# A change to a kernel

A Trainium2 kernel in raw Bass. Each change is traced through the code before it is run; then its result is given, and at the end why.

## The inputs

From the reference program:

~~~python
D_MODEL = 1024
BATCH = 1
SEQ = 512
DEPTH = 1
CHUNK = 64
D_MIX = D_MODEL
D_A = D_MIX // 2
D_B = D_MIX - D_A
H_A = 8
DH_A = D_A // H_A
H_B = 8
DH_B = D_B // H_B
SGU_BLOCK = 128
Q_BLOCK = 128
D_FF = 2816
N_SUB = 3
OFF_Z_A = 0
OFF_Q = 2 * D_A
OFF_K = OFF_Q + D_B
OFF_V = OFF_K + D_B
OFF_F = OFF_V + D_B
N_IN = OFF_F + H_B
EPS = 1e-6
NEG_INF = -1e30
_first_inputs = first_inputs
_narrow_inputs = first_inputs
D_MIX_2 = D_MODEL
D_RWKV = D_MIX_2 // 2
D_CONV = D_MIX_2 - D_RWKV
HEAD_SIZE = 64
N_HEADS = D_RWKV // HEAD_SIZE
LORA_W = 64
LORA_A = 64
LORA_G = 128
CONV_WIDTH = 31
D_SHIFT = 3 * D_RWKV + LORA_W + LORA_A + LORA_G
D_IN = D_SHIFT + 2 * D_CONV
RMS_EPS = 1e-6
GN_EPS = 64e-5
LN_EPS = 1e-5
DECAY_SCALE = math.exp(-0.5)
_first_inputs_2 = second_inputs
_narrow_inputs_2 = second_inputs
DEPTH_3 = 2
ROPE_THETA = 10000.0
A_HEADS = D_MODEL // 128
A_HEAD_DIM = 64
D_A_3 = A_HEADS * A_HEAD_DIM
IDX_HEADS = 8
IDX_DIM = 32
TOPK_MAX = 256
B_HEADS = D_MODEL // 256
def setup_inputs(seed=0):
    out = dict(first_inputs(seed))
    for name, value in second_inputs(seed + 1).items():
        if name != "x":
            out[name + "_2"] = value
    for name, value in third_inputs(seed + 2).items():
        if name != "x":
            out[name + "_3"] = value
    return out
def setup_inputs(seed=0):
    import zlib
    import numpy as np
    out = dict(_drawn_inputs(seed))
    spreads = {}
    factors = {'ffn1_norm_post_2': 2.754,
     'g_mix_3': 8.0,
     'lam_q1_3': 8.0,
     'lam_k1_3': 8.0,
     'lam_q2_3': 8.0,
     'lam_k2_3': 8.0,
     'g_subln_3': 25.296,
     'g_ffn_3': 8.0,
     'g_final_3': 8.881}
    for name, (base, spread) in spreads.items():
        noise = np.random.default_rng([zlib.crc32(name.encode()), seed]).standard_normal(out[name].shape)
        drawn = base * np.exp(spread * noise) if base else spread * noise
        out[name] = jnp.asarray(drawn.astype(out[name].dtype))
    for name, factor in factors.items():
        out[name] = (out[name] * factor).astype(out[name].dtype)
    return out
~~~

## The kernel

This version passes the check below. Parts that the changes do not touch are left out, as marked.

~~~python
from contextlib import ExitStack
import numpy as np
import concourse.bass as bass
from concourse import mybir
F32 = mybir.dt.float32
F32R = mybir.dt.float32r
BF16 = mybir.dt.bfloat16
ACT = mybir.ActivationFunctionType
ALU = mybir.AluOpType
AX = mybir.AxisListType.X
P = 128
S = 512
D = 1024
KD = D // P
FF = 2816
KF = FF // P
NT = S // P
# ... lines 18 to 26 left out
EPS = 1e-6
# ... lines 28 to 33 left out
    def add(self, name, k=1):
        self.n[name] = self.n.get(name, 0) + k
        return self.n[name]
class Chain:
    def __init__(self, eng, sem):
        self.eng, self.sem, self.n = eng, sem, 0
# ... lines 40 to 76 left out
def build_program(nc, T, plan):
# ... lines 78 to 81 left out
    with ctx:
# ... lines 83 to 86 left out
        A = sb("A", [P, KF, S])
        R = sb("R", [P, S])
        R0 = sb("R0", [P, S])
        V = sb("V", [P, S])
# ... lines 91 to 93 left out
        ONES = sb("ONES", [P, P])
# ... lines 95 to 99 left out
        with nc.sbuf_tensor("HH", [P, KD, S], F32R) as HH, nc.sbuf_tensor("HL", [P, KD, S], F32R) as HL, \
             nc.sbuf_tensor("AH", [P, 2, 2, S], F32R) as AH, nc.sbuf_tensor("AL", [P, 2, 2, S], F32R) as AL:
            pass
        G = sb("G", [P, 24, S])
        Y, SQ = A[:, 0:KD, :], A[:, KD:2 * KD, :]
        PS = [ctx.enter_context(nc.psum_tensor(f"PS{b}", [P, S], F32)) for b in range(8)]
        cols, cn = T["cols"], T["cncols"]
        sems = {}
        def sem(name):
            if name not in sems:
                sems[name] = ctx.enter_context(nc.semaphore(name))
            return sems[name]
# ... lines 112 to 132 left out
        hh_done, hl_done, out_done = sem("hh_done"), sem("hl_done"), sem("out_done")
# ... lines 134 to 168 left out
        PT = G[:, 5:10, :].rearrange("p a s -> p (a s)").rearrange("p (b n) -> p b n", b=2)
# ... lines 170 to 174 left out
        p_ready, pt_done, pt_evac, pv_done, pv_evac = (sem(n) for n in ("p_ready", "pt_done", "pt_evac", "pv_done", "pv_evac"))
        proj_evac, consts_ready = sem("proj_evac"), sem("consts_ready")
        IDENT = const("ident")
        def two_halves(x):
            return x.rearrange("p a s -> p (a s)").rearrange("p (b n) -> p b n", b=2)
# ... lines 180 to 190 left out
        def turned_to(pair, k):
            if not pair["two"]:
                return PT[:, 1, (0, 512, 1024)[k]:(512, 1024, 1280)[k]], slice(0, (512, 512, 256)[k])
            if k == 4:
                return PT[:, :, 1024:1280], slice(0, 512)
            return PT[:, k // 2, k % 2 * 512:k % 2 * 512 + 512], slice(0, 512)
        def turn_plan(pairs, beside):
            slots = []
            for n in range(len(pairs) + 1):
                for m, ks in ((n - 1, (3, 4)), (n, (0, 1, 2))):
                    slots += [("turn", m, k) for k in ks if 0 <= m < len(pairs) and k < len(turn_groups(pairs[m]))]
                slots += [("beside", n, x) for x in beside.get(n, ())]
            turns = [x for x in slots if x[0] == "turn"]
            last = {n: max(x for x, y in enumerate(turns) if y[1] == n) for n in range(len(pairs))}
            return slots, turns, last
# ... lines 206 to 212 stand in the diff
            def product(pair, x, i):
                rows = slice(64 * x, 64 * x + 64)
                nc.tensor.matmul(score_bank(x, i), pair["q"](i)[rows], pair["k"]((i + 1) * P)[rows], start=True, stop=False)
            def additions(pair, x, i):
# ... lines 217 to 221 left out
            def scores(n, part):
                if not 0 <= n < len(pairs):
                    return
                pair, g = pairs[n], g0 + n
                if part == 0:
                    before_scores(n)
# ... lines 228 to 239 left out
            def other_half(n):
                if 0 <= n < len(pairs):
                    pe.wait_ge(half_scored, g0 + n + 1)
                    product(pairs[n], 1, 1)
                    additions(pairs[n], 1, 1).then_inc(scores_done, 1)
            def free_bank(key):
# ... lines 246 to 250 left out
                return turn_bank(t, slots, key)
            def turn(n, k):
                if ("turn", n, k) not in slots:
                    return
                pair, g = pairs[n], g0 + n
# ... lines 256 to 259 left out
                bank = free_bank(("turn", n, k))
                for x, b, at in turn_groups(pair)[k]:
                    for i in range(b, NT):
                        c = at + (i - b) * P
                        last = nc.tensor.transpose(bank[:, c:c + P], probs(pair, g, x, i)[:, b * P:(b + 1) * P], IDENT)
                last.then_inc(pt_done, 1)
                released.append((pt_evac, e0 + turns.index(("turn", n, k)) + 1))
            def attend(n):
                if not 0 <= n < len(pairs):
                    return
                before_attend(n)
                pair, g = pairs[n], g0 + n
                if g >= 1:
                    pe.wait_ge(pv_evac, g)
                heads = (0, 1) if pair["two"] else (1,)
                needs = {0: 2, 1: 3, 2: 4} if pair["two"] else {0: 0, 1: 1, 2: 2}
                for a, b in enumerate((0, 1, 3, 2)):
                    if b in needs:
                        pe.wait_ge(pt_evac, e0 + turns.index(("turn", n, needs[b])) + 1)
                    for x in heads:
                        rows = slice(64 * x, 64 * x + 64) if pair["two"] else slice(0, P)
                        last = nc.tensor.matmul(PS[BANK_O][rows, b * P:S], pair["v"](x, b),
                                                PT[:, x, K_AT[b]:K_AT[b] + S - b * P], start=a == 0, stop=a == NT - 1)
                last.then_inc(pv_done, 1)
            for n in range(-1, len(pairs) + 1):
                other_half(n)
                scores(n + 1, 0)
# ... lines 287 to 292 stand in the diff
                    turn(n, k)
                for x in beside.get(n, ()):
                    released.append(add(free_bank(("beside", n, x)), x))
# ... lines 296 to 302 stand in the diff
                if not 0 <= n < len(pairs):
                    return
                pair, g = pairs[n], g0 + n
                act.wait_ge(neg_ready, 3 * g + part + 1)
                if part == 0 and n >= 2:
                    act.wait_ge(pt_done, e0 + last_turn[n - 2] + 1)
                elif part == 0 and e0:
                    act.wait_ge(pt_done, e0)
                for i in PARTS[part]:
                    for x in range(2):
                        c = STAT_AT[i][x]
                        last = nc.scalar.activation(probs(pair, g, x, i), score_bank(x, i), ACT.Exp,
                                                    bias=ATT[:, g % 2, 1, c:c + 1], scale=pair["scale"],
                                                    accum_out=ATT[:, g % 2, 2, c:c + 1])
                last.then_inc(exp_done, 1)
            def copy_turned(n, k):
                if ("turn", n, k) not in slots:
                    return
                e = e0 + turns.index(("turn", n, k))
                act.wait_ge(pt_done, e + 1)
                if k == 0 and g0 + n >= 1:
                    act.wait_ge(pv_done, g0 + n)
                to, cols_ = turned_to(pairs[n], k)
                src = turn_bank(t, slots, ("turn", n, k))[:, cols_]
                if len(to.shape) == 3:
                    src = src.rearrange("p (b n) -> p b n", b=2)
                nc.scalar.activation(to, src, ACT.Copy).then_inc(pt_evac, 1)
            for n in range(-1, len(pairs) + 1):
                copy_turned(n - 1, 3)
# ... lines 332 to 337 stand in the diff
                between(n)
            t.add("pairs", len(pairs))
            t.add("slots", len(slots))
            t.add("turns_done", len(turns))
        def dve_attention(dve, t, pairs, chain, beside={}, between=lambda n: None, meanwhile=lambda n: None):
            g0 = t("pairs")
            slots, turns, _ = turn_plan(pairs, beside)
            def maxima(n, part):
                if not 0 <= n < len(pairs):
                    return
                pair, g = pairs[n], g0 + n
# ... lines 349 to 354 left out
                nc.vector.tensor_scalar(ATT[:, g % 2, 1, PART_STATS[part]], ATT[:, g % 2, 0, PART_STATS[part]], -pair["scale"],
                                        None, ALU.mult).then_inc(neg_ready, 1)
            def weigh(n, part):
                if not 0 <= n < len(pairs):
                    return
                pair, g = pairs[n], g0 + n
# ... lines 361 to 378 left out
            def copy_out(n):
                if 0 <= n < len(pairs):
                    dve.wait_ge(pv_done, g0 + n + 1)
                    nc.vector.tensor_copy(pairs[n]["dest"], PS[BANK_O][:]).then_inc(pv_evac, 1)
# ... lines 383 to 394 left out
            t.add("turns_done", len(turns))
            dve.wait_ge(pv_evac, t("pairs"))
        def pe_bank(pe, t, j):
            if j >= 8:
                pe.wait_ge(proj_evac, t("proj") + j - 7)
            return j % 8
        TOKEN_BLOCKS = 3
        def pe_token_unit(pe, t, h, w, u, banks, free=lambda i: None, order=range(NT)):
            h["unit_arrives"](w + u)
            wh, wl = (x[:, (w + u) % 2, :].rearrange("p (k c) -> p k c", k=4) for x in (WH, WL))
            for n, i in enumerate(order):
                if u == 0:
                    free(i)
                for k in range(4):
                    kk = 4 * u + k
                    last = h["mm3"](PS[banks[i]][:], HH[:, kk, i * P:(i + 1) * P], HL[:, kk, i * P:(i + 1) * P],
                                    wh[:, k, :], wl[:, k, :], kk == 0, kk == KD - 1)
                if u == 1 and n < TOKEN_BLOCKS:
                    last.then_inc(token_done, 1)
            last.then_inc(w_used, 1)
            if u == 1:
                t.add("tokens", TOKEN_BLOCKS)
        def act_token_blocks(act, t, used, evacuate, order=range(NT)):
            tokens = t.add("tokens", TOKEN_BLOCKS) - TOKEN_BLOCKS
            for n, i in enumerate(order):
                if n < TOKEN_BLOCKS:
                    act.wait_ge(token_done, tokens + n + 1)
                else:
                    act.wait_ge(w_used, used)
                evacuate(i)
        U1, V1, Q1 = E[:, 0:4, :], E[:, 4:8, :], E[:, 9:13, :]
        PB1 = [two_halves(G[:, 0:5, :]), two_halves(E[:, 4:9, :])]
        K1, VA1, YB1 = A[:, 4:8, :], G[:, 16:20, :], G[:, 12:16, :]
        WT1, YA1 = A[:, 16:18, :].rearrange("p a (h i) -> p (a h) i", i=P), A[:, 18:22, :]
# ... lines 429 to 435 stand in the diff
            sem(n) for n in ("ln_var", "v_normed", "sgu_done", "ya_ready", "lf_done", "nc_ready", "ya_sq"))
        sgu_read = sem("sgu_read")
        def pairs_fox():
            def pair(m):
                def added(x, i):
                    rows = slice(64 * x, 64 * x + 64)
                    pick = PICK[rows, 2 * m + x:2 * m + x + 1].to_broadcast([64, P])
                    return [(pick, NCR[rows, 0:(i + 1) * P], 0), (IDB[:], MKC[:], i * P)]
                return dict(two=True, q=lambda i: Q1[:, m, i * P:(i + 1) * P], k=lambda w: K1[:, m, 0:w], added=added, scale=1.0,
# ... lines 445 to 454 left out
        def pe_mix1(pe, t, sub, h):
# ... lines 456 to 465 left out
            proj0 = t("proj")
            def gating_unit():
                pe.wait_ge(v_normed, 1)
                pe.wait_ge(wt_masked, 1)
                pe.wait_ge(proj_evac, proj0 + 17)
# ... lines 471 to 491 left out
            pe.wait_ge(proj_evac, proj0 + 18)
            h["norm"](4)
            pe.wait_ge(proj_evac, t.add("proj", j))
# ... lines 495 to 498 left out
            pe_attention(pe, t, pairs_fox(), before_turns=lambda: pe.wait_ge(r_done, t("norms")), before_attend=sums_before)
            h["norm"](4, bank=PS[1], part=(2, 3))
            t.add("w", 11)
        def act_mix1(act, t, sub, h):
# ... lines 503 to 507 left out
            nc.scalar.activation(F2, F1, ACT.Abs).then_inc(proj_evac, 1)
            split(w + 2)
            for n in (1, 2):
                done(n)
                for c in range(2):
                    m = 2 * (n - 1) + c
                    nc.scalar.activation(U1[:, m, :], PS[(1 + m) % 8][:], ACT.Gelu_apprx_tanh).then_inc(proj_evac, 1)
# ... lines 515 to 517 left out
            act_token_blocks(act, t, w + 5, lambda i: nc.scalar.activation(
                V1[:, i, :], PS[(5 + i) % 8][:], ACT.Gelu_apprx_tanh).then_inc(proj_evac, 1))
            split(w + 6)
            for n in (5, 6):
                done(n)
                for c in range(2):
                    m = 2 * (n - 5) + c
                    nc.scalar.activation(Q1[:, m, :], PS[(9 + m) % 8][:], ACT.Copy, scale=0.125).then_inc(proj_evac, 1)
                split(w + n + 2)
                if n == 5:
# ... lines 528 to 530 left out
                    nc.scalar.activation(ST1[:, :, 8], ST1[:, :, 8], ACT.Exp, scale=-0.5).then_inc(ln_r0, 1)
                    chain(nc.scalar.activation(F2, F2, ACT.Exp, scale=-1.0))
                    nc.scalar.activation(F2, F2, ACT.Ln, bias=1.0).then_inc(lf_done, 1)
            for n in (7, 8):
                done(n)
                for c in range(2):
                    m = 2 * (n - 7) + c
                    nc.scalar.activation(K1[:, m, :], PS[(13 + m) % 8][:], ACT.Copy).then_inc(proj_evac, 1)
# ... lines 539 to 541 left out
            for m in range(4):
                act.wait_ge(ya_ready, m + 1)
                nc.scalar.activation(SQ[:, m, :], YA1[:, m, :], ACT.Square).then_inc(sq_done, 1)
            act_token_blocks(act, t, w + 11, lambda i: nc.scalar.activation(
                VA1[:, i, :], PS[(17 + i) % 8][:], ACT.Copy).then_inc(proj_evac, 1), (3, 0, 1, 2))
# ... lines 547 to 549 left out
            def square(m):
                act.wait_ge(pv_evac, m + 1)
                nc.scalar.activation(SQ[:, m, :], YB1[:, m, :], ACT.Square).then_inc(sq_done, 1)
# ... lines 553 to 558 left out
        def dve_mix1(dve, t, sub, h):
# ... lines 560 to 565 left out
            for i in range(NT):
                dve.wait_ge(proj_evac, base + 6 + i)
# ... lines 568 to 570 left out
            nc.vector.tensor_scalar(ST1[:, :, 7], ST1[:, :, 7], EPS, None, ALU.add).then_inc(ln_var, 1)
            split(w + 7)
            v_, r0_, tmp = ST1[:, :, 7], ST1[:, :, 8], ST1[:, :, 10]
# ... lines 574 to 601 left out
            for m in range(4):
                dve.wait_ge(sgu_done, m + 1)
                ya = YA1[:, m, :].rearrange("p (n i) -> p n i", n=NT)
                bias = SGB[:, m * P:(m + 1) * P].unsqueeze(1).to_broadcast([P, NT, P])
# ... lines 606 to 608 left out
            t.add("proj", 21)
            h["rsqrt"](4)
            dve.wait_ge(ya_ready, 4)
            lo = h["low"](Y, order=K_ORDER["mix1"])
            def gated(n):
                if n == 0:
                    split(w + 12)
                if n in (0, 1):
                    for m in (2 * n, 2 * n + 1):
                        nc.vector.scalar_tensor_tensor(Y[:, m, :], YA1[:, m, :], col("gnorm_a", m), R[:], ALU.mult, ALU.mult)\
                            .then_inc(t_ready, 1)
                if n == 4:
                    lo(2)
                    lo(3)
            dve_attention(dve, t, pairs_fox(), chain, between=gated)
            lo(0)
            lo(1)
            h["rsqrt"](4, bank=PS[1])
            for m in range(4):
                nc.vector.scalar_tensor_tensor(Y[:, 4 + m, :], YB1[:, m, :], col("gnorm_b", m), R[:], ALU.mult, ALU.mult)\
                    .then_inc(t_ready, 1)
                if m >= 1:
                    lo(3 + m)
            lo(7)
# ... lines 633 to 644 stand in the diff
        W3 = sb("W3", [P, NT, 8])
        M8 = sb("M8", [P, 8])
        GLU_LAST = sb("GLU_LAST", [P, S + 30])
        LAM = sb("LAM", [P, 8])
        IW3 = A[0:8, 19, :]
# ... lines 650 to 656 stand in the diff
        lam_in, lam_sum, lam_exp = sem("lam_in"), sem("lam_sum"), sem("lam_exp")
        TOPK = 128
        MARK = -3.0e38
        LAM_INIT = [0.8 - 0.6 * float(np.exp(-0.3 * layer)) for layer in range(2)]
        N_PROJ3 = 28
        ROPED = [(0, 0, 32, IK3)] + [(1, c, 32, IQ3[:, c, :]) for c in range(2)]
        for first_unit, x_ in ((2, QA3), (8, QB3), (4, KA3), (10, KB3)):
            for m_ in range(4):
                ROPED.append((first_unit + m_ // 2, m_ % 2, 64, x_[:, m_, :]))
# ... lines 666 to 674 stand in the diff
            return [(n, r) for n, r in enumerate(ROPED) if r[0] == u]
        AUX3 = [("lambda", 0), ("weights", 0)]
        for u_ in range(1, U3):
            for c_ in (0, 1):
                AUX3 += [("dots", d) for d in DOTS_AFTER.get((u_, c_), [])]
        BANK3 = {key: 6 + n % 2 for n, key in enumerate(AUX3)}
        PROJ3, n_ = {}, 0
        for u_ in range(U3):
            k_ = {0: 2, 6: 0, 7: 4, 12: 0, 13: 4}.get(u_, 2)
            PROJ3[u_] = list(range(n_, n_ + k_))
            n_ += k_
        assert n_ == N_PROJ3
        def pair_diff(hd):
            return dict(two=False, q=lambda i: QB3[:, hd, i * P:(i + 1) * P], k=lambda w: KB3[:, hd, 0:w],
                        added=lambda x, i: [(IDB[:], MKB[:], i * P)], scale=0.125, v=lambda x, k: VB3[:, k, hd * P:(hd + 1) * P],
                        dest=OB3[:, hd, :], minus=LAM[:, 7:8], p=PB3)
        def pair_dsa(m):
            return dict(two=True, q=lambda i: QA3[:, m, i * P:(i + 1) * P], k=lambda w: KA3[:, m, 0:w],
                        added=lambda x, i: [(IDB[:], MK3[:, SC_AT[i]:SC_AT[i] + (i + 1) * P] if i else MKB[:], 0)],
# ... lines 694 to 700 stand in the diff
            pool.wait_ge(hl_done, hl0)
            pool.wait_ge(w_used, w0)
            for to, n in zip(ROPE[64] + ROPE[32], ("cos64", "sin64", "cos32", "sin32")):
                pool.dma_start(to, T[n]).then_inc(m3_loads, 16)
            n = pool_t.add("m3")
            pool.wait_ge(m3_loads, 64 * n)
            for n, (_, c, size, to) in enumerate(ROPED):
                x, n_all = TURN3[n % 3], pool_t.add("turns")
# ... lines 709 to 711 left out
                pool.wait_ge(sin_done, n_all)
                pool.tensor_tensor(to, x, SIN3[n % 2], ALU.add).then_inc(roped, 1)
                pool.wait_ge(roped, n_all)
        def pe_mix3(pe, t, sub, h):
# ... lines 716 to 724 stand in the diff
                    kind, before = AUX3[n - 2]
                    if kind == "dots":
                        pe.wait_ge(dots_read, dots0 + DOTS.index(before) + 1)
                    elif kind == "weights":
# ... lines 729 to 732 left out
            def dot(d):
                i, hd = d
                if d == DOTS[0]:
                    pe.wait_ge(roped, turns0 + 3)
                r0 = 32 * (hd % 4)
                nc.tensor.matmul(aux(("dots", d))[:, 0:(i + 1) * P], IQ3[r0:r0 + 32, hd // 4, i * P:(i + 1) * P],
                                 IK3[r0:r0 + 32, 0:(i + 1) * P], start=True, stop=True).then_inc(dots_done, 1)
            def between(u):
                def after(c):
                    if u == 1 and c == 0:
                        t.add("iw")
                        pe.wait_ge(proj_evac, proj0 + 2)
                        out = aux(("weights", 0))
                        for i in range(NT):
                            last = nc.tensor.transpose(out[:, 8 * i:8 * i + 8], IW3[:, i * P:(i + 1) * P], IDENT[0:8, 0:8])
                        last.then_inc(iw_turned, 1)
                    for d in DOTS_AFTER.get((u, c), []):
                        dot(d)
                return after
            h["unit_arrives"](w)
            wh, wl = h["blocks"](w)
            ps = bank(0)
            for k in range(KD):
                pe.wait_ge(hl_done, t("hl") - KD + k + 1)
                h["mm3"](ps[:], wh[:, k, :], wl[:, k, :], HH[:, k, :], HL[:, k, :], k == 0, k == KD - 1)
            ps = bank(1)
            for k in range(KD):
                last = h["mm3"](ps[:], wh[:, KD + k, :], wl[:, KD + k, :], HH[:, k, :], HL[:, k, :], k == 0, k == KD - 1)
            last.then_inc(w_used, 1)
            pe.wait_ge(lam_in, t.add("lam"))
            nc.tensor.matmul(aux(("lambda", 0))[:, 0:2], ONES[:], LAM[:, 0:2], start=True, stop=True).then_inc(lam_sum, 1)
            for u in range(1, U3):
                if u not in TOKENS3:
                    h["unit_arrives"](w + u)
# ... lines 767 to 792 stand in the diff
            def read_dots(u, c):
                for i, hd in DOTS_AFTER.get((u, c), []):
                    n = dots0 + DOTS.index((i, hd)) + 1
                    act.wait_ge(dots_done, n)
                    if n > 2:
# ... lines 798 to 816 stand in the diff
                        n = [(r[0], r[1]) for r in ROPED].index((u, c))
                        if turns0 + n >= 3:
                            act.wait_ge(roped, turns0 + n - 2)
                        ins = nc.scalar.activation(TURN3[n % 3], ps[:], ACT.Copy)
                    ins.then_inc(proj_evac, 1)
                if u == 0:
                    act.wait_ge(lam_sum, t.add("lam"))
                    nc.scalar.activation(LAM[:, 2:4], PS[BANK3["lambda", 0]][:, 0:2], ACT.Exp).then_inc(lam_exp, 1)
                if u == 1:
# ... lines 826 to 849 stand in the diff
            dve.wait_ge(m3_loads, 64 * t.add("m3"))
            lam = cols[f"lam{layer}"]
            nc.vector.tensor_tensor(LAM[:, 0:2], PV[:, lam:lam + 2], PV[:, lam + 2:lam + 4], ALU.mult).then_inc(lam_in, 1)
            g_sub = col(f"g_sub{layer}", 0)
            chain(nc.vector.tensor_scalar(g_sub, g_sub, 1.0 - LAM_INIT[layer], None, ALU.mult))
            rounds = list(ROUNDS)
            def rope(n, r):
                dve.wait_ge(proj_evac, proj0 + PROJ3[r[0]][r[1]] + 1)
                if turns0 + n >= 2:
                    dve.wait_ge(roped, turns0 + n - 1)
                nc.vector.stream_shuffle(SIN3[n % 2], TURN3[n % 3], SWAP).then_inc(swapped, 1)
                dve.wait_ge(swapped, turns0 + n + 1)
                nc.vector.tensor_tensor(SIN3[n % 2], SIN3[n % 2], ROPE[r[2]][1], ALU.mult).then_inc(sin_done, 1)
            def scores(i):
                return SC3[:, SC_AT[i]:SC_AT[i] + (i + 1) * P]
            def weigh(i, hd):
                n = dots0 + DOTS.index((i, hd)) + 1
                dve.wait_ge(dots_read, n)
# ... lines 868 to 876 left out
            def take(i, n):
                chain(nc.vector.max(M8[:], scores(i)))
                chain(nc.vector.match_replace(scores(i), M8[:], scores(i), MARK))
                if n == TOPK // 8 - 1:
                    ins = nc.vector.tensor_scalar(MK3[:, SC_AT[i]:SC_AT[i] + (i + 1) * P], scores(i), MARK / 2, -BIG,
# ... lines 882 to 896 stand in the diff
                    chain(nc.vector.tensor_scalar(LAM[:, 7:8], LAM[:, 7:8], -LAM_INIT[layer], None, ALU.add))
                for _ in range(TAKES.get(u, 0)):
                    take(*rounds.pop(0))
            t.add("w", U3)
# ... lines 901 to 932 stand in the diff
        U2 = 11
        DECAY = float(np.exp(-0.5))
        TAPS = 31
        R2, K2, V2 = E[:, 0:4, :], E[:, 4:8, :], E[:, 8:12, :]
        LO2, XG2, SEG2 = E[:, 12, :], E[:, 13, :], E[:, 14, :]
        C2 = A[:, 16:20, :]
        GLU = A[:, 8:12, :].rearrange("p a s -> p (a s)")[:, 0:3 * (S + TAPS - 1)].rearrange("p (m s) -> p m s", m=3)
        RP2 = G[:, 16:21, :].rearrange("p a s -> p (a s)")[:, 0:4 * (S + 1)].rearrange("p (m s) -> p m s", m=4)
        B2, LW2, KK2, CC2, BV2 = G[:, 0:4, :], G[:, 4:8, :], G[:, 8:12, :], G[:, 12:16, :], G[:, 16:20, :]
        T2, V2W, R0W, RW = A[:, 0:4, :], A[:, 4:8, :], A[:, 8:12, :], A[:, 12:16, :]
        BH2, KH2, MU2 = G[:, 20, :], G[:, 21, :], E[:, 15, :]
        LEVELS = G[:, 22:24, :].rearrange("p a s -> p (a s)")
        TOK2 = A[:, 0:4, :]
        AU2 = A[:, 4:12, :]
        TI2 = A[:, 12:16, :]
        ML2, XS2, AV2, TZ2 = G[:, 4:6, :], G[:, 6:8, :], G[:, 12, :], G[:, 13:15, :]
        HS2 = A[:, 12:16, :].rearrange("p a (c v) -> p (a c) v", v=CH)
        PC2 = sb("PC2", [P, 4, NC2])
        LU2, GU2 = A[:, 20, :], A[:, 21, :]
        m2_loads, m2_zero, glu_done, gate_done, shifted = (
            sem(n) for n in ("m2_loads", "m2_zero", "glu_done", "gate_done", "shifted"))
        V_5, R0_5, R_5 = G[:, 8:13, :], G[:, 0:5, :], E[:, 0:5, :]
# ... lines 955 to 960 left out
        act_steps = [("low rank",), ("sig d",), ("sig a",), ("kk sq",), ("kk r0",), ("before",), ("inverse",), ("decays",)]
# ... lines 962 to 993 left out
        def stepper(eng, name):
            order = {"pe": pe_steps, "act": act_steps, "dve": dve_steps}[name]
# ... lines 996 to 1038 left out
        def pe_mix2(pe, t, sub, h):
            w, proj0 = t("w"), t("proj")
# ... lines 1041 to 1043 left out
            for u in range(U2):
# ... lines 1045 to 1047 left out
                elif u >= 8:
                    pe.wait_ge(proj_evac, proj0 + 2 * (u - 8) + 2)
# ... lines 1050 to 1052 left out
            pe.wait_ge(proj_evac, t("proj"))
# ... lines 1054 to 1106 left out
        def pair_products(pe, m, raise_, after):
# ... lines 1108 to 1182 left out
            for half in range(2):
                rows = slice(64 * half, 64 * half + 64)
# ... lines 1185 to 1192 left out
        def act_mix2(act, t, sub, h):
# ... lines 1194 to 1197 left out
            for u in range(U2):
# ... lines 1199 to 1204 left out
                else:
                    for c in range(2):
# ... lines 1207 to 1209 left out
                        ac(RP2[:, q % 4, 1:], PS[(2 * u + c) % 8][:], ACT.Copy).then_inc(proj_evac, 1)
# ... lines 1211 to 1258 left out
            for m in range(4):
                after("dve", "c out", m)
                ac(Y[:, 4 + m, :], C2[:, m, :], ACT.Silu, bias=col("conv_ln_b", m)).then_inc(silu2, 1)
            act.wait_ge(silu2, 4)
            h["high"](Y, given=KD, ready=lambda m: m < 4 and after("dve", "out", m))
        def dve_mix2(dve, t, sub, h):
# ... lines 1265 to 1271 left out
            def shift(q):
                dest = (R2, K2, V2)[q // 4][:, q % 4, :] if q < 12 else (LO2, XG2)[q - 12]
                dve.wait_ge(proj_evac, t("proj") + q + 1)
                now, before = RP2[:, q % 4, 1:], RP2[:, q % 4, 0:S]
                chain(v.tensor_tensor(V[:], before, now, ALU.subtract))
                v.scalar_tensor_tensor(dest, V[:], col("mu", q), now, ALU.mult, ALU.add).then_inc(shifted, 1)
# ... lines 1278 to 1338 left out
            for m in range(4):
# ... lines 1340 to 1345 left out
                for n in range(NT):
                    for par in range(2):
                        after("pe", "au", m, n, par)
                        q = 2 * n + par
                        ps = PS[4 + q % 4][:].rearrange("p (a b t) -> p a b t", a=2, b=2)
# ... lines 1351 to 1412 left out
            lo = h["low"](Y)
# ... lines 1414 to 1419 left out
            for m in (4, 0, 1, 2, 3):
                r, r0, v_ = R_5[:, m, :], R0_5[:, m, :], V_5[:, m, :]
# ... lines 1422 to 1457 left out
        def _(sp):
            sp.dma_start(PV[:], T["pv"]).then_inc(params, 16)
            sp.dma_start(ONES[:], T["ones"]).then_inc(params, 16)
# ... lines 1461 to 1481 left out
            for m in range(KD):
                sp.wait_ge(t_ready if plan["final"] else x_done, final + (m + 1 if plan["final"] else KD))
                sp.dma_start(T["out"][m * P:(m + 1) * P, :], (Y if plan["final"] else X)[:, m, :]).then_inc(stored, 16)
            sp.wait_ge(stored, 16 * KD)
        @block.gpsimd
        def _(pool):
# ... lines 1488 to 1498 left out
        def _(pe):
# ... lines 1500 to 1528 left out
            def norm(n=KD, src=None, order=None, weights=None, bank=None, part=None):
                e = t("norms") if part and part[0] else t.add("norms")
                src = SQ if src is None else src
                bank = PS[4 + e % 2] if bank is None else bank
# ... lines 1533 to 1541 left out
            def norm_added():
# ... lines 1543 to 1547 left out
                nc.tensor.matmul(PS[4 + e % 2][:], ONES[:], SQ[:, ORDER[-1], :], start=False, stop=True).then_inc(stat_done, 1)
# ... lines 1549 to 1615 left out
            def out_projection(order):
                w = t("w")
                t.add("hl", KD)
                for u in range(4):
# ... lines 1620 to 1624 left out
                    for c, k in pairs:
                        m = ORDER[2 * u + c]
                        if u == 0 and c == 0:
                            pe.wait_ge(hl_done, t("hl") - KD + order.index(k) + 1)
# ... lines 1629 to 1667 left out
        def _(act):
            t = Tally()
            chain = Chain(act, sem("act_chain"))
            def split(w, i=0):
                if w >= n_w:
                    return
                act.wait_ge(raw_loaded[w % 2], 16 * (w // 2 + 1) + 8 * i)
                if w >= 2:
                    act.wait_ge(w_used, w - 1 + i)
                nc.scalar.activation(WH[:, w % 2, :], RAW[:, w % 2, :], ACT.Copy).then_inc(w_hi, 1)
            def rsqrt(n=KD, bank=None):
# ... lines 1679 to 1682 left out
                nc.scalar.activation(R0[:], (PS[4 + e % 2] if bank is None else bank)[:], ACT.Ln, bias=EPS_COL, scale=1.0 / (n * P)).then_inc(ln_done, 1)
                act.wait_ge(ln_done, e)
                nc.scalar.activation(R0[:], R0[:], ACT.Exp, scale=-0.5).then_inc(r0_done, 1)
            def norm_in(order):
                if t("norms"):
                    act.wait_ge(stat_done, t("norms"))
                for j, m in enumerate(order):
                    if t("x"):
                        act.wait_ge(x_done, t("x") - KD + j + 1)
                    nc.scalar.activation(SQ[:, m, :], X[:, m, :], ACT.Square).then_inc(sq_done, 1)
                rsqrt()
            def high(src, shift=None, given=0, ready=lambda m: None, order=range(KD), part=range(KD)):
# ... lines 1695 to 1751 left out
            for s, sub in enumerate(plan["subs"]):
# ... lines 1753 to 1763 left out
                if sub["post"]:
                    act.wait_ge(stat_done, t("norms"))
                    for j, m in enumerate(ORDER):
                        out_wait(act, t, sub, j)
                        nc.scalar.activation(SQ[:, m, :], PS[m][:], ACT.Square).then_inc(sq_done, 1)
# ... lines 1769 to 1779 left out
        def _(dve):
            t = Tally()
            chain = Chain(dve, sem("dve_chain"))
            def split(w, i=0):
                if w >= n_w:
                    return
                dve.wait_ge(w_hi, w + 1 + i)
                nc.vector.tensor_tensor(WL[:, w % 2, :], RAW[:, w % 2, :], WH[:, w % 2, :].bitcast(F32),
                                        ALU.subtract).then_inc(w_lo, 1)
            def rsqrt(n=KD, bank=None):
# ... lines 1790 to 1795 left out
                nc.vector.scalar_tensor_tensor(R[:], R[:], 1.5, R0[:], ALU.add, ALU.mult).then_inc(r_done, 1)
                dve.wait_ge(r_done, e)
            def low(src, shift=None, order=range(KD)):
                def one(m):
                    dve.wait_ge(hh_done, hh0 + list(order).index(m) + 1)
# ... lines 1801 to 1805 left out
            def norm_in(gain, shift, summed=False):
                if not summed:
                    rsqrt()
                lo = low(Y, shift) if gain != plan["final"] else None
# ... lines 1810 to 1891 left out
            def modulation(a, b):
                bank = PS[6][:, a:b]
# ... lines 1894 to 1927 left out
            for s, sub in enumerate(plan["subs"]):
# ... lines 1929 to 1939 left out
                if sub["post"]:
                    copied = post_copies(s)
                    for j, m in enumerate(ORDER[:-1]):
                        dve.wait_ge(sq_done, t("sq") + j + 1)
                        if m in copied:
                            nc.vector.tensor_copy(Y[:, m, :], PS[m][:]).then_inc(y_evac, 1)
# ... lines 1946 to 1954 left out
                    ready = term(0)
                    for m in range(KD):
# ... lines 1957 to 1961 left out
                        ready = following
# ... lines 1963 to 2004 left out
def more_arrays(a, plan):
    def rows(v):
# ... lines 2007 to 2147 left out
~~~

## The check

Each version is built for the chip and then run in the instruction-level simulator with its race detector on. The run must end, and the outputs must be finite and agree with the reference within bounds. A version can fail by a data race, a semaphore race, a deadlock, NaN or inf, wrong values, a read of memory that it has not written, or a refusal by the build. The simulator fills memory that was never written with NaN and refuses most reads of bytes that still belong to an earlier tile.

## Change 1, to the kernel above

~~~diff
--- before.py
+++ after.py
@@ -206,7 +206,7 @@
         def turn_bank(t, slots, key):
             return PS[TURN_BANKS[(t("slots") + slots.index(key)) % 2]]
         def pe_attention(pe, t, pairs, before_scores=lambda n: None, before_turns=lambda: None, beside={}, add=None,
-                         before_attend=lambda n: None):
+                         before_attend=lambda n: None, after_first=lambda: None):
             g0, e0 = t("pairs"), t("turns_done")
             slots, turns, last_turn = turn_plan(pairs, beside)
             released = []
@@ -287,6 +287,8 @@
                 turn(n - 1, 3)
                 turn(n - 1, 4)
                 scores(n + 1, 1)
+                if n == -1:
+                    after_first()
                 attend(n - 1)
                 scores(n + 1, 2)
                 for k in range(3):
@@ -296,7 +298,7 @@
             t.add("pairs", len(pairs))
             t.add("slots", len(slots))
             t.add("turns_done", len(turns))
-        def act_attention(act, t, pairs, beside={}, between=lambda n: None):
+        def act_attention(act, t, pairs, beside={}, between=lambda n: None, after_scores=lambda n: None):
             g0, e0 = t("pairs"), t("turns_done")
             slots, turns, last_turn = turn_plan(pairs, beside)
             def exps(n, part):
@@ -332,6 +334,7 @@
                 copy_turned(n - 1, 4)
                 exps(n, 2)
                 exps(n + 1, 0)
+                after_scores(n)
                 for k in range(3):
                     copy_turned(n, k)
                 exps(n + 1, 1)
@@ -429,7 +432,7 @@
         LNG, LNB, SGB = G[:, 20, :], G[:, 21, :], G[:, 22, :]
         F1, F2, NC1 = (A[0:8, c, :] for c in (12, 13, 14))
         NCR = DECAY[:, :]
-        K_ORDER = {"mix1": [2, 3, 0, 1, 4, 5, 6, 7]}
+        K_ORDER = {"mix1": [2, 3, 0, 1, 4, 5, 6, 7], "mix3": [2, 4, 0, 1, 5, 6, 7, 3]}
         ST1 = G[:, 23, 0:12 * NT].rearrange("p (i x) -> p i x", i=NT)
         m1_loads, wt_masked, v_ready1, ln_r0 = (sem(n) for n in ("m1_loads", "wt_masked", "v_ready1", "ln_r0"))
         ln_var, v_normed, sgu_done, ya_ready, lf_done, nc_ready, ya_sq = (
@@ -633,12 +636,11 @@
         kinds_ = [sub_["kind"] for sub_ in plan["subs"]]
         QA3, KA3, VA3 = E[:, 0:4, :], E[:, 4:8, :], E[:, 8:12, :]
         QB3, KB3, VB3 = A[:, 0:4, :], A[:, 4:8, :], A[:, 12:16, :]
-        PB3 = [two_halves(G[:, 0:5, :]), two_halves(G[:, 16:21, :])]
+        PB3 = [two_halves(G[:, 16:21, :]), two_halves(G[:, 0:5, :])]
         IQ3, IK3, OB3 = A[:, 16:18, :], A[:, 18, :], G[:, 12:16, :]
         SC3 = A[:, 19:22, :].rearrange("p a s -> p (a s)")
         SC_AT = {1: 0, 2: 256, 3: 640}
         ROPE = {64: (G[:, 16, :], G[:, 17, :]), 32: (G[:, 18, :], G[:, 19, :])}
-        SUB_V, SUB_R0 = A[:, 12:16, :], A[:, 8:12, :]
         TURN3 = [G[:, 20, :], G[:, 21, :], R0[:]]
         SIN3 = [V[:], R[:]]
         MK3 = G[:, 22:24, :].rearrange("p a s -> p (a s)").bitcast(BF16)
@@ -650,7 +652,7 @@
         SWAP = [(i + 16) % 32 for i in range(32)]
         m3_loads, swapped, roped = (sem(n) for n in ("m3_loads", "swapped", "roped"))
         iw_turned, iw_taken = sem("iw_turned"), sem("iw_taken")
-        sub_y = sem("sub_y")
+        sub_y, sub_root, sub_spread = sem("sub_y"), sem("sub_root"), sem("sub_spread")
         cos_done, sin_done = sem("cos_done"), sem("sin_done")
         sub_squared, sub_summed, sub_read, sub_r0 = (sem(n) for n in ("sub_squared", "sub_summed", "sub_read", "sub_r0"))
         dots_done, dots_read, weighed, keys_taken = (sem(n) for n in ("dots_done", "dots_read", "weighed", "keys_taken"))
@@ -666,9 +668,10 @@
         ROPED.sort(key=lambda r: (r[0], r[1]))
         ROUNDS = [(i, n) for i in (1, 2, 3) for n in range(TOPK // 8)]
         DOTS = [(i, hd) for i in (1, 2, 3) for hd in range(8)]
-        SLOTS3 = [(u, c) for u in (3, 4, 5, 6, 7) for c in ((0, 1) if u < 6 else (0,))]
+        SLOTS3 = [(3, 1), (4, 0), (4, 1), (5, 0), (5, 1), (6, 0), (7, 0), (8, 0)]
         DOTS_AFTER = {x: DOTS[3 * n:3 * n + 3] for n, x in enumerate(SLOTS3)}
-        TAKES = {4: 2, 5: 2, 6: 1, 7: 8, 8: 7, 9: 5, 10: 4, 11: 4, 12: 3, 13: 5}
+        TAKES = {4: 3, 5: 4, 6: 7, 7: 7, 8: 6, 9: 5, 10: 4, 11: 3, 12: 3, 13: 3}
+        TAKES_LATE = {1: 1, 2: 2}
         U3 = 14
         TOKENS3 = {6: (VA3, 0), 7: (VA3, 1), 12: (VB3, 0), 13: (VB3, 1)}
         def turns_of(u):
@@ -694,7 +697,9 @@
                         scale=0.125, v=lambda x, k: VA3[:, k, (2 * m + x) * 64:(2 * m + x + 1) * 64],
                         dest=Y[:, m, :], minus=None, p=PB3)
         PAIRS3 = [pair_diff(hd) for hd in range(4)] + [pair_dsa(m) for m in range(4)]
-        SUB_AT = {5: (0,), 6: (1, 2), 7: (3,)}
+        SUB_AT = {6: (0,)}
+        def bank3(j):
+            return j % 6 if j < 24 else 4 + (j - 24 + 2) % 4
         pool_t = Tally()
         def pool_mix3(pool, name):
             w0, hl0 = starts[name]
@@ -716,9 +721,11 @@
             w, proj0, turns0, dots0 = t("w"), t("proj"), t("turns"), t("dots")
             t.add("hl", KD)
             def bank(j):
-                if j >= 6:
-                    pe.wait_ge(proj_evac, proj0 + j - 5)
-                return PS[j % 6]
+                if bank3(j) >= 6:
+                    pe.wait_ge(dots_read, dots0 + len(DOTS))
+                elif j >= 6:
+                    pe.wait_ge(proj_evac, proj0 + (j - 5 if j < 24 else bank3(j) + 19))
+                return PS[bank3(j)]
             def aux(key):
                 n = AUX3.index(key)
                 if n >= 2:
@@ -767,26 +774,41 @@
                     for j in PROJ3[u]:
                         bank(j)
                     h["project"](w + u, [j % 6 for j in PROJ3[u]], between=between(u))
-                elif TOKENS3[u][1] == 0:
+                elif u < 12 and TOKENS3[u][1] == 0:
                     for x in range(2):
-                        pe_token_unit(pe, t, h, w + u, x, [j % 6 for j in PROJ3[u + 1]], lambda i: bank(PROJ3[u + 1][i]))
-                        for c in (0, 1):
-                            between(u + x)(c)
+                        pe_token_unit(pe, t, h, w + u, x, [bank3(j) for j in PROJ3[u + 1]], lambda i: bank(PROJ3[u + 1][i]))
+                        between(u + x)(0)
             t.add("turns", len(ROPED))
             t.add("dots", len(DOTS))
             t.add("proj", N_PROJ3)
-            pe.wait_ge(proj_evac, t("proj"))
-            pe.wait_ge(roped, t("turns"))
             t.add("keys_taken")
+            last_banks = [bank3(j) for j in PROJ3[13]]
+            pe_token_unit(pe, t, h, w + 12, 0, last_banks, lambda i: bank(PROJ3[13][i]))
             def before_scores(n):
+                if n == 0:
+                    pe.wait_ge(roped, t("turns"))
+                    pe.wait_ge(proj_evac, proj0 + 22)
                 if n == 4:
                     pe.wait_ge(keys_taken, t("keys_taken"))
-            def sum_of_squares(bank, j):
-                pe.wait_ge(sub_squared, t.add("sub"))
-                nc.tensor.matmul(bank[:], ONES[:], SQ[:, j, :], start=True, stop=True).then_inc(sub_summed, 1)
-                return sub_read, t("sub")
-            pe_attention(pe, t, PAIRS3, before_scores, beside=SUB_AT, add=sum_of_squares)
-            pe.wait_ge(pv_evac, t("pairs"))
+            def last_values():
+                pe_token_unit(pe, t, h, w + 12, 1, last_banks)
+                pe.wait_ge(proj_evac, t("proj"))
+            def sums_of_squares(bank, _):
+                pe.wait_ge(sub_squared, t.add("sub", 4))
+                for j in range(4):
+                    last = nc.tensor.matmul(bank[32 * j:32 * j + 32, :], ONES[:, 0:32], SQ[:, j, :], start=True, stop=True)
+                last.then_inc(sub_summed, 1)
+                return sub_read, t.add("sub_read")
+            def spread_roots(n):
+                if n == 7:
+                    pe.wait_ge(sub_root, t.add("sub_root"))
+                    for j in range(4):
+                        rows = slice(32 * j, 32 * j + 32)
+                        last = nc.tensor.matmul(PS[j][:], IDENT[rows, 32 * j:32 * j + 1].to_broadcast([32, P]), R[rows, :],
+                                                start=True, stop=True)
+                    last.then_inc(sub_spread, 1)
+            pe_attention(pe, t, PAIRS3, before_scores, beside=SUB_AT, add=sums_of_squares, before_attend=spread_roots,
+                         after_first=last_values)
             t.add("w", U3)
         def act_mix3(act, t, sub, h):
             w, split, turns0, dots0 = t("w"), h["split"], t("turns"), t("dots")
@@ -798,19 +820,21 @@
                         act.wait_ge(weighed, n - 2)
                     nc.scalar.activation(SG[:, n % 2, 0:(i + 1) * P], PS[BANK3["dots", (i, hd)]][:, 0:(i + 1) * P],
                                          ACT.Relu, scale=float(32 ** -0.5)).then_inc(dots_read, 1)
-            for u in range(U3):
+            def token_blocks(u):
+                act_token_blocks(act, t, w + u + 1, lambda i: nc.scalar.activation(
+                    TOKENS3[u][0][:, i, :], PS[bank3(PROJ3[u][i])][:], ACT.Copy).then_inc(proj_evac, 1))
+            for u in range(U3 - 1):
                 if u in TOKENS3 and TOKENS3[u][1]:
-                    act_token_blocks(act, t, w + u + 1, lambda i: nc.scalar.activation(
-                        TOKENS3[u][0][:, i, :], PS[PROJ3[u][i] % 6][:], ACT.Copy).then_inc(proj_evac, 1))
+                    token_blocks(u)
                     read_dots(u, 0)
-                    read_dots(u, 1)
                     split(w + u + 2)
                     continue
                 read_dots(u, 0)
                 act.wait_ge(w_used, w + u + 1)
+                read_dots(u, 1)
                 split(w + u + 2)
                 for c, j in enumerate(PROJ3[u]):
-                    ps = PS[j % 6]
+                    ps = PS[bank3(j)]
                     if u == 0 and c == 1:
                         ins = nc.scalar.activation(IW3, ps[0:8, :], ACT.Copy, scale=float(8 ** -0.5))
                     else:
@@ -826,24 +850,36 @@
                     act.wait_ge(iw_turned, t.add("iw"))
                     nc.scalar.activation(W3[:].rearrange("p i h -> p (i h)"), PS[BANK3["weights", 0]][:, 0:8 * NT], ACT.Copy)\
                         .then_inc(iw_taken, 1)
-                read_dots(u, 1)
             t.add("w", U3)
             t.add("turns", len(ROPED))
             t.add("dots", len(DOTS))
-            n0, g0 = t("sub_squares"), t("pairs")
+            g0 = t("pairs")
             def sub_square(j):
                 act.wait_ge(pv_evac, g0 + j + 1)
                 nc.scalar.activation(SQ[:, j, :], OB3[:, j, :], ACT.Square).then_inc(sub_squared, 1)
-            def sub_norm(n):
-                for j in {4: (0, 1), 5: (2,), 6: (3,)}.get(n, ()):
+            def sub_squares(n):
+                for j in {4: (0, 1), 5: (2, 3)}.get(n, ()):
                     sub_square(j)
-            act_attention(act, t, PAIRS3, SUB_AT, sub_norm)
-            act.wait_ge(sub_read, n0 + 4)
-            h["chain"](nc.scalar.activation(SUB_R0, SUB_V, ACT.Ln))
-            nc.scalar.activation(SUB_R0, SUB_R0, ACT.Exp, scale=-0.5).then_inc(sub_r0, 1)
-            t.add("sub_squares", 4)
+            def beside_scores(n):
+                if n == 7:
+                    act.wait_ge(sub_read, t.add("sub_read"))
+                    h["chain"](nc.scalar.activation(R0[:], V[:], ACT.Ln))
+                    nc.scalar.activation(R0[:], R0[:], ACT.Exp, scale=-0.5).then_inc(sub_r0, 1)
+            def last_values(n):
+                if n == -1:
+                    token_blocks(13)
+                    split(w + 15)
+                sub_squares(n)
+            act_attention(act, t, PAIRS3, SUB_AT, last_values, beside_scores)
             t.add("sub_y", 4)
-            h["high"](Y, given=KD, ready=lambda m: act.wait_ge(pv_evac, g0 + 5 + m) if m < 4 else act.wait_ge(sub_y, t("sub_y") - 7 + m))
+            def ready(m):
+                if m < 4:
+                    act.wait_ge(pv_evac, g0 + 5 + m)
+                else:
+                    act.wait_ge(sub_y, t("sub_y") - 7 + m)
+                if m == 5:
+                    act.wait_ge(pv_done, g0 + 8)
+            h["high"](Y, given=KD, order=K_ORDER["mix3"], ready=ready)
         def dve_mix3(dve, t, sub, h):
             w, split, chain = t("w"), h["split"], h["chain"]
             turns0, dots0, proj0, layer = t("turns"), t("dots"), t("proj"), sub["layer"]
@@ -882,15 +918,13 @@
                                                   ALU.is_gt, ALU.mult)
                     if i == 3:
                         ins.then_inc(keys_taken, 1)
-            for u in range(U3):
+            for u in range(U3 - 1):
+                for n, r in turns_of(u - 1):
+                    rope(n, r)
                 for c in (0, 1):
-                    if c == 1:
-                        split(w + u + 2)
                     for d in DOTS_AFTER.get((u, c), []):
                         weigh(*d)
-                    for n, r in turns_of(u - 1):
-                        if r[1] == c:
-                            rope(n, r)
+                split(w + u + 2)
                 if u == 1:
                     dve.wait_ge(lam_exp, t.add("lam"))
                     chain(nc.vector.tensor_tensor(LAM[:, 7:8], LAM[:, 3:4], LAM[:, 2:3], ALU.subtract))
@@ -901,32 +935,36 @@
             t.add("proj", N_PROJ3)
             t.add("turns", len(ROPED))
             t.add("dots", len(DOTS))
-            n0 = t("sub")
-            def sub_norm(n):
-                for j in SUB_AT.get(n - 1, ()):
+            lo = h["low"](Y, order=K_ORDER["mix3"])
+            def meanwhile(n):
+                if n == 0:
+                    split(w + 15)
+                    for _ in range(TAKES[13]):
+                        take(*rounds.pop(0))
+                if n == 7:
                     dve.wait_ge(sub_summed, t.add("sub"))
-                    bank = turn_bank(t, turn_plan(PAIRS3, SUB_AT)[0], ("beside", n - 1, j))
-                    nc.vector.tensor_scalar(SUB_V[:, j, :], bank[:], 1.0 / P, EPS, ALU.mult, ALU.add).then_inc(sub_read, 1)
-            def rounds_left(n):
-                for _ in range({0: 3, 1: 2, 2: 2}.get(n, 0)):
+                    bank = turn_bank(t, turn_plan(PAIRS3, SUB_AT)[0], ("beside", 6, 0))
+                    nc.vector.tensor_scalar(V[:], bank[:], 1.0 / P, EPS, ALU.mult, ALU.add).then_inc(sub_read, 1)
+            def between(n):
+                for _ in range(TAKES_LATE.get(n, 0)):
                     take(*rounds.pop(0))
-            dve_attention(dve, t, PAIRS3, chain, SUB_AT, rounds_left, sub_norm)
+                if n == 7:
+                    dve.wait_ge(sub_r0, t.add("sub_r0"))
+                    chain(nc.vector.tensor_tensor(R[:], R0[:], R0[:], ALU.mult))
+                    chain(nc.vector.scalar_tensor_tensor(R[:], R[:], -0.5, V[:], ALU.mult, ALU.mult))
+                    nc.vector.scalar_tensor_tensor(R[:], R[:], 1.5, R0[:], ALU.add, ALU.mult).then_inc(sub_root, 1)
+                if n == 8:
+                    dve.wait_ge(sub_spread, t.add("sub_spread"))
+                    for m in range(4):
+                        nc.vector.scalar_tensor_tensor(Y[:, 4 + m, :], OB3[:, m, :], g_sub, PS[m][:], ALU.mult, ALU.mult)\
+                            .then_inc(sub_y, 1)
+                        if m < 2:
+                            lo((2, 4)[m])
+                    t.add("sub_y", 4)
+            dve_attention(dve, t, PAIRS3, chain, SUB_AT, between, meanwhile)
             assert not rounds
-            dve.wait_ge(sub_r0, t.add("sub_r0"))
-            tmp = V[:]
-            for m in range(4):
-                r0, v_ = SUB_R0[:, m, :], SUB_V[:, m, :]
-                chain(nc.vector.tensor_tensor(tmp, r0, r0, ALU.mult))
-                chain(nc.vector.scalar_tensor_tensor(tmp, tmp, -0.5, v_, ALU.mult, ALU.mult))
-                chain(nc.vector.scalar_tensor_tensor(tmp, tmp, 1.5, r0, ALU.add, ALU.mult))
-                last = nc.vector.scalar_tensor_tensor(Y[:, 4 + m, :], OB3[:, m, :], g_sub, tmp, ALU.mult, ALU.mult)
-                last.then_inc(sub_y, 1)
-                if m < 3:
-                    dve.wait_ge(sub_y, t("sub_y") + m + 1)
-            t.add("sub_y", 4)
-            lo = h["low"](Y)
             dve.wait_ge(sub_y, t("sub_y"))
-            for m in range(8):
+            for m in K_ORDER["mix3"][2:]:
                 lo(m)
         CH = 64
         NC2 = S // CH
~~~

### Trace

**Step 1. The hunks in order.**
- `pe_attention` gains `after_first`, called at n == -1 after scores(0,1). `act_attention` gains `after_scores(n)`.
- `K_ORDER` gains "mix3": [2,4,0,1,5,6,7,3].
- `PB3` halves are swapped: G[16:21] first, then G[0:5]. `SUB_V` and `SUB_R0` go.
- New semaphores are `sub_root` and `sub_spread`.
- `SLOTS3`, `TAKES`, `TAKES_LATE`, `SUB_AT` and `bank3` change.
- PE: the last V projection is split around scores of pair 0. The four sums go to one bank in quadrants. Roots are spread to PS[0..3]. The final `pv_evac` wait is removed.
- ACT: `token_blocks(13)` moves into attention, one Ln/Exp works on V and R0, and `high` is reordered.
- DVE: ropes come before weighs, the loop is shortened, and roots and Y[4..7] move into `between`.

**Step 2. Counts of takes.** TAKES over u=4..12 gives 3+4+7+7+6+5+4+3+3 = 42, TAKES[13] is 3 and late is 1+2. The sum is 48, equal to 3*16 ROUNDS, so `assert not rounds` holds. The i=1 dots (0..7) end in slot (4,1), and takes start after the weighs of u=4. Cumulative takes are 14 after u=6, so i=2 starts at u=7; its dots 8..15 end in (6,0). Takes reach 32 after u=9, so i=3 starts at u=10; its dots end in (8,0). All scores are complete before their first take.

**Step 3. Projection banks.** PROJ3[11] is [22,23] and PROJ3[13] is [24..27]. `bank3(24..27)` gives 6, 7, 4, 5. Banks 6 and 7 wait for `dots_read` of all 24 dots. Bank 4 waits proj0+23, which is the evacuation of j=22 (22%6=4). Bank 5 waits proj0+24, j=23. Both are exact. Pair 0's scores wait proj0+22, which covers j=18..21 in banks 0..3. Do parts 0 and 1 stay within banks 0..3 while 4..7 hold open accumulation groups? `score_bank` and `PARTS` are in omitted lines. The printed order places part 2 after `last_values`, which waits for all proj evacuations. Nothing shown contradicts it.

**Step 4. Aliasing of G with HH and HL.** HH and HL are opened and closed just before `G = sb(...)`, so they share its space: HH is G[0:8], HL is G[8:16]. Unit w+13 still reads them after scores(0,0).
- Does any attention write hit them too early? If g0 is even (4 and 8 pairs per sub), pair 0 writes probabilities to PB3[0] = G[16:21], outside HH and HL.
- G16..19 are rope tables and G20 is TURN3[0]. Scores of pair 0 wait `roped`, so pool is finished.
- Pair 1 writes G[0:5] in exps(1,0), at ACT n=0, after `token_blocks(13)` waited `w_used` for w+14. PT = G[5:10] is first written at n=0 too. The swap is what makes this safe.

**Step 5. Deadlock in the late projection.** PE at n=-1 does scores(0,0), scores(0,1), then unit w+13. That unit's splits are made at u=11 by both engines. ACT at n=-1 does exps(0,0), exps(0,1), then token_blocks(13) and split(w+15), which needs w_used w+14. DVE's split(w+15) in meanwhile(0) waits for that `w_hi`. ACT needs only maxima of parts 0 and 1 for this. The DVE loop is omitted, but maxima(0,2) cannot be needed by ACT's between(-1), since exps(0,2) comes at n=0. No cycle is seen.

**Step 6. Dots and ropes.** In a middle unit, u=4, ACT reads dots (4,0), waits w_used w+5, reads (4,1), then splits. The third dot of a slot reuses the first's bank and waits its `dots_read`; ACT waits `weighed` n-2, given by DVE after rope(u-1). Those ropes need `proj_evac` of unit 3 from ACT's previous trip. PE's callback after c=1 sits in omitted `project`, but the old code also read (u,1) after the same `w_used` wait. Unit 12 ropes unit 11, so dropping u=13 loses none.

**Step 7. Sum of squares.** ACT squares heads 0,1 at n=4 and 2,3 at n=5 into A[8:12], which attention does not use. PE waits `sub_squared` 4 at n=6. Each matmul has M=32 and writes quadrant j of one bank with start=True. The Trainium skill on PSUM says clearing acts per bank and quadrant, so the four do not disturb each other; column tiles may share a bank. DVE reads at meanwhile(7), and the next user of that slot's bank, turn(6,4), waits `sub_read`. The old beside at n=5 had the same spacing. Per-sub tallies are sub +4 and sub_read +1 on PE, sub +1 on DVE, sub_read +1 on ACT; these match the increments.

**Step 8. Roots and spreading.** V and R0 were SIN3/TURN3, finished by `roped`. V goes to ACT through `sub_read`, R0 to DVE through `sub_r0`, and R to PE through `sub_root`. The product with `IDENT[rows, 32*j:32*j+1]` broadcast picks row 32j of R, so PS[j] holds head j's root on all partitions. Row tiles 0..96 write separate banks, as the skill on PSUM demands of different row tiles that write at the same time. Are the score reads of PS[0..3] over? ACT's `sub_r0` follows exps(7,2), and the last turns need the weighed probabilities. DVE's STT has one PSUM tensor, which is legal.

**Step 9. HH/HL writes at the end.** HH[5..7] = G[5..7] is PT, read by attend(7); `ready(5)` waits pv_done g0+8, and 6 and 7 follow. HH[0..4] is pair 7's probabilities, consumed when copy_turned(7,4) saw `pt_done`. HL[2] is G10, unused. HL[4] is OB3[0], already read by the first STT. HL[0], HL[1] are PT, written after `dve.wait_ge(pv_evac, ...)`. HL[5..7] come after `sub_y`. For m=4, the wait is t-3, the first increment, so lo(4) cannot lock.

**Step 10. The removed `pv_evac` wait and PS[1..3].** PE may start the output projection at hl_done 1, after lo(2), while DVE still reads PS[1..3] and perhaps BANK_O. The first banks used are ORDER[0] and ORDER[1], and `ORDER`, `BANK_O` and part of `out_projection` are omitted. The mix1 code reads PS[1] in the final rsqrt after lo(0), lo(1), so its early projection bank is not 1 unless guarded. The third `hl_done` follows DVE's pv_evac wait, so later banks are covered. This stays open but leans safe. The `order` that PE receives is likewise omitted; mix1's entry suggests a lookup by kind.

**Step 11. Weighing.** Counts, aliases and chains close. The riskiest new access is the early write of PS[ORDER[0]] against DVE's reads of PS[1..3] and BANK_O. Only the per-k `pe.wait_ge(hl_done, ...)` guards it in print. Forecast: the version should pass, with a PSUM race as the main alternative.

Verdict before the run: it passes the check (chance of passing: 71 in 100).

### Result

The version passed the check. It also gave the right result on a Trainium2 chip.

## Why change 1 passed

A near version failed with a data race:

~~~text
RaceCondition: Single-core race (core 0)
WRITE(HH) without proper synchronization with prior op READ(G) which is PE instruction #10472, but this WRITE is only synchronized with PE instructions through #10471.
Prior Instruction I-8691 :  PE Matmult wait:S[pt_evac]>=50 out=[dt.float32@PS7_set:[[512, 64], [1, 512]]] in=[dt.float32@G_set+2560:[[12288, 128], [1, 512]], dt.float32@E_set+4480:[[8192, 128], [1, 64]]] start_tensor_calc=True stop_tensor_calc=False tile_size=(128, 64) tile_position=(0, 0) 
[cut]
~~~

From that version to this one:

~~~diff
--- before.py
+++ after.py
@@ -873,6 +873,12 @@
             act_attention(act, t, PAIRS3, SUB_AT, last_values, beside_scores)
             t.add("sub_y", 4)
-            h["high"](Y, given=KD, order=K_ORDER["mix3"],
-                      ready=lambda m: act.wait_ge(pv_evac, g0 + 5 + m) if m < 4 else act.wait_ge(sub_y, t("sub_y") - 7 + m))
+            def ready(m):
+                if m < 4:
+                    act.wait_ge(pv_evac, g0 + 5 + m)
+                else:
+                    act.wait_ge(sub_y, t("sub_y") - 7 + m)
+                if m == 5:
+                    act.wait_ge(pv_done, g0 + 8)
+            h["high"](Y, given=KD, order=K_ORDER["mix3"], ready=ready)
         def dve_mix3(dve, t, sub, h):
             w, split, chain = t("w"), h["split"], h["chain"]
~~~

The easiest place to break is the reuse of `PT = G[:, 5:10, :]` by HH. HH shares G's space, so `HH[:, 5, :]` lies on G[5], which holds turned probabilities that pair 7's `attend` reads.

In "mix3" order, `high` handles m=5 before m=3. Without the extra line, m=5 waits only for `sub_y`. That increment follows `sub_spread`, which PE raises in `before_attend`, ahead of pair 7's value products. The wait that covers those products, `pv_evac` at g0+8, comes only with m=3, last in the order. The line `act.wait_ge(pv_done, g0 + 8)` at m == 5 closes the gap, and m=6 and 7 follow it on ACT.

The near version's message fits. The prior read is `G_set+2560`, which is 5*512, with a second operand at `E_set+4480`, which is 8*512+384: VA3 block 0 for m=3, x=0. It is PE #10472, and the write is ordered only through #10471, likely the last spread product. The message names HH but no row; row 5 is inferred from the address and the differing line.

The deciding rule comes from the message: a write must be ordered after the prior read of the same bytes. The near version was not run on a chip, as far as shown.

The trace in hindsight. The forecast was right. Step 9 decided it: it placed HH[5..7] on `PT`, named `attend(7)` as the reader and closed it with "`ready(5)` waits pv_done g0+8". Recounted, `sub_y` at m=4 is t-3, the first of four increments, as that step says.

Step 11 ranked a different access as the riskiest: the early projection bank against reads of PS[1..3] and BANK_O. Its deciding lines are left out (`ORDER`, `out_projection`); the simulator reported no conflict there, which settles that doubt for the check only, while the chip run gave the right result. Step 3 (`score_bank`, `PARTS`), step 5 (the DVE loop), step 6 (`project`) and step 10 also rested on omitted lines, and step 10 partly on a guess from mix1.

To carry over. When a change reorders writes into a buffer that shares bytes with another, recheck for each row which wait covers the last reader of those bytes. A wait carried by an earlier row in the old order no longer protects the other rows once that row moves to the end.
